# A change to a kernel

A Trainium2 kernel in raw Bass. Each change is traced through the code before it is run; then its result is given, and at the end why.

## The inputs

From the reference program:

~~~python
D_MODEL = 1024
BATCH = 1
SEQ = 512
DEPTH = 1
LRU_WIDTH = 512
LRU_BLOCKS = 8
LRU_BD = LRU_WIDTH // LRU_BLOCKS
LRU_C = 8.0
CONV_W = 4
DIFF_HEADS = 4
DIFF_HD = 64
DIFF_QBLK = 128
SWA_HEADS = 8
SWA_KV_HEADS = 2
SWA_GROUP = SWA_HEADS // SWA_KV_HEADS
SWA_HD = 64
WINDOW = 128
SWA_BLK = WINDOW
N_BRANCHES = 3
BRANCH_WIDTH = 512
REL_BUCKETS = 32
REL_MAX_DIST = 128
N_ATTN_HEADS = DIFF_HEADS + SWA_HEADS
N_EXPERTS = 32
TOP_K = 4
D_FF = 1024
SWIGLU_LIMIT = 7.0
SWIGLU_ALPHA = 1.702
MOE_BLK = 128
NORM_EPS = 1e-6
NEG_INF = -1e30
IN_SPLITS = (LRU_WIDTH, LRU_WIDTH,
             DIFF_HEADS * 2 * DIFF_HD, DIFF_HEADS * 2 * DIFF_HD, DIFF_HEADS * 2 * DIFF_HD,
             SWA_HEADS * SWA_HD, SWA_KV_HEADS * SWA_HD, SWA_KV_HEADS * SWA_HD,
             N_BRANCHES * D_MODEL)
IN_WIDTH = sum(IN_SPLITS)
DN_HEADS = 8
DN_HEAD_DIM = 64
DN_WIDTH = DN_HEADS * DN_HEAD_DIM
DN_CONV = 3
DN_CHUNK = 64
ATT_GROUPS = ((128, 1), (512, 4), (2048, 16))
N_GROUPS = 3
def setup_inputs(seed=0):
    out = dict(first_inputs(seed))
    for name, value in second_inputs(seed + 1).items():
        if name != "x":
            out[name + "_2"] = value
    return out
def setup_inputs(seed=0):
    import zlib
    import numpy as np
    out = dict(_drawn_inputs(seed))
    spreads = {}
    factors = {'norm_mix': 5.698,
     'norm_ffn': 2.866,
     'conv_b': 3.281,
     'lru_ba': 8.0,
     'lru_bx': 8.0,
     'diff_qnorm': 8.0,
     'diff_knorm': 8.0,
     'diff_lambda': 4.247,
     'diff_subln': 38.121,
     'swa_qnorm': 8.0,
     'swa_knorm': 8.0,
     'swa_sinks': 200.0,
     'b_router': 14.574,
     'b1': 8.0,
     'b2': 42.304,
     'dn_out_norm_w_2': 21.092,
     'attn_q_norm_w_2': 23.759,
     'attn_k_norm_w_2': 22.407,
     'norm2_w_2': 6.488}
    for name, (base, spread) in spreads.items():
        noise = np.random.default_rng([zlib.crc32(name.encode()), seed]).standard_normal(out[name].shape)
        drawn = base * np.exp(spread * noise) if base else spread * noise
        out[name] = jnp.asarray(drawn.astype(out[name].dtype))
    for name, factor in factors.items():
        out[name] = (out[name] * factor).astype(out[name].dtype)
    return out
~~~

## The kernel

This version passes the check below. Parts that the changes do not touch are left out, as marked.

~~~python
from contextlib import ExitStack, contextmanager
import math
import numpy as np
import concourse.bass as bass
from concourse import mybir
F32 = mybir.dt.float32
U32 = mybir.dt.uint32
I32 = mybir.dt.int32
F32R = mybir.dt.float32r
ACT = mybir.ActivationFunctionType
ALU = mybir.AluOpType
AX = mybir.AxisListType
P = 128
T = 512
TT = T // P
D = 1024
DK = D // P
EPS = 1e-6
NEG = -1e30
BW = 512
BC = BW // P
HD = 64
# ... lines 23 to 26 left out
BUCKETS, N_BIAS_HEADS = 32, 12
TOEP = 640
# ... lines 29 to 31 left out
def constants():
# ... lines 33 to 51 left out
    half = slice(0, HD)
# ... lines 53 to 95 left out
    def col(a):
        return np.asarray(a).reshape(-1, P).T
# ... lines 98 to 117 left out
    for name, (_, n) in COLS.items():
# ... lines 119 to 131 left out
def product(nc, out, x, y, start, stop, gives=None):
    first = nc.tensor.matmul(out, x[0], y[0], start=start, stop=False)
    if gives is not None:
        first.then_inc(gives, 1)
    nc.tensor.matmul(out, x[1], y[0], start=False, stop=False)
    return nc.tensor.matmul(out, x[0], y[1], start=False, stop=stop)
class WeightRing:
    def __init__(self, nc, ctx):
# ... lines 140 to 142 left out
        self.used = ctx.enter_context(nc.semaphore("weights_used"))
# ... lines 144 to 147 left out
        self.taken = 0
# ... lines 149 to 175 left out
        for _ in range(n):
# ... lines 177 to 197 left out
    def ahead(self, who, eng, upto):
        end = len(self.units) if self.limit is None else self.limit
        while self.done[who] <= upto and self.done[who] < end:
            t = self.done[who]
            n = self.size(t)
            full, lo = self.buf[:, self.slot(t), 0:n], self.part[:, self.slot(t), 0:n]
            hi = self.part[:, self.hi_slot(t), 0:n]
            if who == "act":
                eng.wait_ge(self.loaded[self.slot(t)], self.landed(t))
                if t - self.base >= self.slots // 2:
                    eng.wait_ge(self.used, t - self.base - self.slots // 2 + 1)
                self.nc.scalar.activation(hi, full, ACT.Copy).then_inc(self.rounded, 1)
            else:
                eng.wait_ge(self.rounded, t - self.base + 1)
                self.nc.vector.tensor_tensor(lo, full, hi, ALU.subtract).then_inc(self.split, 1)
            self.done[who] += 1
    def take(self, pe):
        t = self.taken
        self.taken += 1
        pe.wait_ge(self.split, t - self.base + 1)
        dims = self.units[t][1]
        return self.view(self.part, self.hi_slot(t), dims), self.view(self.part, self.slot(t), dims)
def cols_of(w, k, c0, n=P):
    return w[0][:, k, c0:c0 + n], w[1][:, k, c0:c0 + n]
def build(nc, a, out):
    ctx = ExitStack()
    with ctx:
        dma_ok = ctx.enter_context(nc.allow_non_contiguous_dma(reason="weight tiles are strided"))
        ring = WeightRing(nc, ctx)
        def sb(stack, name, shape, dt=F32):
            return stack.enter_context(nc.sbuf_tensor(name, shape, dt))
# ... lines 229 to 233 left out
        small = sb(ctx, "small", [P, 64])
        ps = ctx.enter_context(nc.psum_tensor("ps", [P, 8, 512], F32))
        K = {}
# ... lines 237 to 240 left out
        ident, head_sum, ones = K["ident"], K["head_sum"], K["ones"]
        def col(name, j=0, n=1):
            base, _ = COLS[name]
            return cols[:, base + j:base + j + n]
        @contextmanager
        def stage(*names):
            with ExitStack() as s:
                sems = [s.enter_context(nc.semaphore(n)) for n in names]
                with nc.Block() as block:
                    yield [block] + sems
                nums = [x.num for x in sems]
                nc.all_engine_barrier(sems_to_clear=range(min(nums), max(nums) + 1))
# ... lines 253 to 257 left out
        ring.slots = 4
        for j in range(2):
            ring.add_pair(wide(w_in, 512 * j), DK, 512, by_rows=False)
        for half in range(2):
# ... lines 262 to 266 left out
        ring.add_pair(wide(w_in, 2560), DK, 512, by_rows=False)
# ... lines 268 to 282 left out
        for src, (rows, n) in up_tiles(0)[0:2]:
# ... lines 284 to 406 left out
        def norm_steps(sems, banks, scale, shift, full, hi, lo):
            summed, rooted, rows_ready, turned, full_ready, odd_ready, hi_ready, lo_ready = sems
# ... lines 409 to 419 left out
            def rows(dve):
# ... lines 421 to 458 left out
        x_flat = x_tok[:, :, :].rearrange("p t d -> p (t d)")
# ... lines 460 to 475 left out
        rel_bias, rows = bias_room[0:BUCKETS, 5376:5376 + N_BIAS_HEADS], bias_room[0:N_BIAS_HEADS, 5504:5504 + TOEP]
        half = TOEP // 2
        first_unit = ring.taken
# ... lines 479 to 655 left out
        def attention(units, stats, s_buf, p_turned):
# ... lines 657 to 663 left out
            with stage("scores_ready", "scores_read", "maxima_ready", "exps_ready", "probs_ready", "turned", "turned_read",
# ... lines 665 to 720 left out
                def _(dve):
# ... lines 722 to 730 left out
                    for i in range(N + 3):
# ... lines 732 to 739 left out
                            nc.vector.tensor_tensor(s, seg_view(s_bank[i % 2], u), u["bias"], ALU.add).then_inc(scores_read, 1)
# ... lines 741 to 752 left out
                        if 1 <= i <= N:
# ... lines 754 to 756 left out
                            sums, recip = stats[:, 1, at_[k]:at_[k + 1]], stats[:, 2, at_[k]:at_[k + 1]]
# ... lines 758 to 911 left out
        def stream(hT, elements, batches, units, order, sq, factors, v_turn, stats, s_buf, p_turned, sub=None, merge=None, side=None, lse_of=None, mods=None):
            N = len(units)
            first_unit = ring.taken
# ... lines 915 to 934 left out
            with stage("group_ready", "bank_free0", "bank_free1", "squared", "summed", "rooted", "factors_ready", "spread_ready",
# ... lines 936 to 993 left out
                def _(pe):
# ... lines 995 to 1024 left out
                    def sums(b):
# ... lines 1026 to 1264 left out
                def _(dve):
                    sinks_seen = [0]
                    def sums(b):
# ... lines 1268 to 1293 left out
                        nc.vector.scalar_tensor_tensor(sub["rows"][h], sub["rows"][h], sub["gain"], ps[:, 2, :], ALU.mult, ALU.mult).then_inc(subbed, 1)
# ... lines 1295 to 1366 left out
                    def sums_to_lse():
                        dve.wait_ge(logs_ready, 1)
                        for g in range(3):
                            def by_head(x):
                                if g == 0:
                                    return x.rearrange("p (t h) -> p t h", t=TT)
                                return x.rearrange("p (c q t) -> p t c q", c=BC, q=2)
# ... lines 1374 to 1408 left out
                        nc.vector.tensor_scalar(sub["gain"], col("diff_subln"), 1.0 - LAMBDA_INIT, None, ALU.mult)
# ... lines 1410 to 1480 left out
        for pair in range(2):
# ... lines 1482 to 1488 left out
        elements.append(dict(kind="v", unit=7, part=0, ends=1, dst=sv, tokens=natural))
# ... lines 1490 to 1533 left out
        def merge_branches(hT, sources, mergedT, sig, gated):
            NB = len(sources)
            first_unit = ring.taken
# ... lines 1537 to 1604 left out
        def project_out(srcT, gate, load_x=None, more=()):
            full, hi, lo = srcT
            first_unit = ring.taken
# ... lines 1608 to 1705 left out
        with stage(*NORM, "tables_loaded", "first_rounded", "hf_even", "hf_odd", "h_turned", "h_ready", "h_stored", "turned_logits", "logits_copied",
# ... lines 1707 to 1758 left out
                nc.tensor.matmul(ps[:, 1, 0:E * TT + E], K["before"], chosen[:, :, :].rearrange("p t e -> p (t e)"), start=True, stop=False)
# ... lines 1760 to 1772 left out
            def _(act):
# ... lines 1774 to 1779 left out
                for k in range(0, DK, 2):
                    act.wait_ge(norm_turned, k + 1)
                    nc.scalar.activation(hfT[:, k, :], ps[:, k % 4, :], ACT.Identity, scale=mod_cols[:, 32 + k:33 + k],
                                         bias=mod_cols[:, 24 + k:25 + k]).then_inc(hf_even, 1)
# ... lines 1784 to 1900 left out
        def experts_pass(rounds, prefetched, sems, joined):
# ... lines 1902 to 1904 left out
            class Turn:
# ... lines 1906 to 1917 left out
                def half(self, o):
# ... lines 1919 to 1956 left out
            (hot_ready, table_ready, table_read, x_turned, xg_rounded, xg_ready, up_read,
             glu_ready, act_ready, hidden_ready, turned, hid_rounded, hid_ready, y_read, y_free,
             b1_loaded, b1_rounded, b1_ready, w_rounded, w_split, b2_summed, b2_added, used, *loaded) = sems
# ... lines 1960 to 1962 left out
            def on_sync(sp):
# ... lines 1964 to 1966 left out
                def load_tile(t, o, src, dims):
                    q, slot, _, _ = t.half(o)
                    if not (t.first and prefetched):
                        sp.wait_ge(used, q + (free0 - 6))
                    room = ring.buf[:, 2 * slot:2 * slot + 2, :].rearrange("p s n -> p (s n)").rearrange("p (a b) -> p a b", a=dims[0])
                    sp.dma_start(room, src).then_inc(loaded[slot], 16)
                def prologue(t):
                    if rounds:
                        sp.wait_ge(used, t.q0 + free0)
                    load_b1(0)
                    if prefetched:
                        for o in (0, 2):
                            sp.nop().then_inc(loaded[t.half(o)[1]], 16)
                def turn(t):
# ... lines 1981 to 1990 left out
                    if t.more:
                        sp.wait_ge(used, t.half(0)[0] + (1 + free0))
# ... lines 1993 to 1995 left out
            def on_gpsimd(pool):
# ... lines 1997 to 2004 left out
                def one_round(r):
# ... lines 2006 to 2009 left out
                    def freed(e):
                        pool.wait_ge(y_stored[e % 2], 8 * E * r + 16 * (e // 2 + 1) + before)
                        pool.nop().then_inc(y_free, 1)
# ... lines 2013 to 2020 left out
                with when_needed(pool):
# ... lines 2022 to 2024 left out
                    pool.nop().then_inc(x_turned, 2)
                    pool.nop().then_inc(y_free, 2)
                    for r in range(max(rounds, 1)):
                        one_round(r)
            def on_tensor(pe):
# ... lines 2030 to 2034 left out
                def up(t):
# ... lines 2036 to 2040 left out
                    for k in range(DK):
# ... lines 2042 to 2048 left out
                        last.then_inc(used, 1)
                def down(t):
# ... lines 2051 to 2053 left out
                    for m in range(4):
# ... lines 2055 to 2064 left out
                        last.then_inc(used, 1)
# ... lines 2066 to 2088 left out
                def turn(t):
# ... lines 2090 to 2099 left out
                    if not t.last:
                        pe.wait_ge(xg_ready, t.i + 2 if t.more else t.i + 1)
                        for s in range(2):
# ... lines 2103 to 2105 left out
                            last.then_inc(turned, 1)
                with when_needed(pe):
                    if not prefetched:
                        nc.tensor.nop().then_inc(used, 8)
                    each_turn(pe, prologue, turn)
            def on_scalar(act):
                def round_half(t, o):
                    h = t.half(o)
                    act.wait_ge(loaded[h[1]], t.landed(o))
                    act.wait_ge(used, h[0] + (free0 - 3))
# ... lines 2116 to 2124 left out
                def read_out(t):
                    buf = 1 - t.parity
                    act.wait_ge(y_free, t.i)
                    act.wait_ge(used, t.half(3 if t.last else 11)[0] + (1 + free0))
                    nc.scalar.activation(y_out[:, buf, :], ps[:, 6:8, :].rearrange("p b n -> p (b n)"), ACT.Copy).then_inc(y_read, 1)
                def prologue(t):
# ... lines 2131 to 2134 left out
                    else:
                        act.nop().then_inc(w_rounded, 4)
                    round_inputs(t.i + 1)
                def turn(t):
                    if not t.first:
                        for s in range(2):
                            act.wait_ge(turned, t.i * 2 + (s - 1))
                            nc.scalar.activation(hid_hi[:, 4 * s:4 * s + 4, :],
                                                 ps[:, 4 + s, :].rearrange("p (c n) -> p c n", c=4), ACT.Copy).then_inc(hid_rounded, 1)
                    if not t.last:
# ... lines 2145 to 2148 left out
                        for s in range(2):
                            act.wait_ge(glu_ready, t.i * 2 + (s + 1))
                            half = slice(512 * s, 512 * s + 512)
                            nc.scalar.activation(glu[:, half], glu[:, half], ACT.Gelu_apprx_sigmoid).then_inc(act_ready, 1)
# ... lines 2153 to 2159 left out
                with when_needed(act):
# ... lines 2161 to 2163 left out
                    act.nop().then_inc(y_read, 1)
                    each_turn(act, prologue, turn)
            def on_vector(dve):
# ... lines 2167 to 2207 left out
                def turn(t):
# ... lines 2209 to 2214 left out
                    if not t.last:
# ... lines 2216 to 2219 left out
                        dve.wait_ge(used, t.half(7)[0] + (1 + free0))
                        for s in range(2):
                            pairs = ps[:, 2 * s:2 * s + 2, :].rearrange("p b (n two) -> p b n two", two=2)
                            half = slice(512 * s, 512 * s + 512)
# ... lines 2224 to 2232 left out
                        for s in range(2):
                            half = slice(512 * s, 512 * s + 512)
# ... lines 2235 to 2255 left out
        with stage(*pass_sems, *[f"late_{n}" for n in pass_sems], *[f"late_tiles_loaded{n}" for n in range(4)], "joined",
                   "first_rows", "second_rows", "third_rows", *[f"last_rows{t}" for t in range(TT)], "second_added", "x_ready", "tiles_loaded") as (
                block, *sems):
            n = len(pass_sems)
            joined, first_rows, second_rows, third_rows, *last_rows, second_added, x_ready, tiles_loaded = sems[2 * n + 4:]
            of_pass = experts_pass(0, True, sems[0:n] + ring.loaded[0:4], joined)
            of_rounds = experts_pass(T // P - 1, False, sems[n:2 * n + 4], joined)
            halves_used = sems[n - 1]
# ... lines 2264 to 2300 left out
            def _(dve):
# ... lines 2302 to 2307 left out
                for j, rows in ((1, second_rows), (2, third_rows)):
                    dve.wait_ge(rows, 16)
# ... lines 2310 to 2334 left out
        ring.limit = None
# ... lines 2336 to 2341 left out
        h1T = (h1T_hi, h1T_lo)
        dn_out, dn_out_part = twin(nc, ctx, "dn_out", [P, TT, BW])
        dn = ctx.enter_context(ExitStack())
        k_tok = sb(dn, "k_tok", [P, TT, BW])
        v_tok = sb(dn, "v_tok", [P, TT, BW])
# ... lines 2347 to 2349 left out
        g_cum = sb(dn, "g_cum", [P, TT, 16])
# ... lines 2351 to 2355 left out
        q_rinv = sb(dn, "q_rinv", [P, TT, 8])
# ... lines 2357 to 2370 left out
        first_unit = ring.taken
        x_mid = nc.dram_tensor("x_mid", (T, D), F32).ap()
        with stage(*NORM, "x_stored", "ab_loaded", "w_ab_rounded", "w_ab_ready", "abT_ready", "abT_read", "ab_ready", "ab_biased", "ab_exp", "g_ready", "cum_ready",
# ... lines 2374 to 2380 left out
            norm_root, norm_factors, norm_rows, norm_turn, norm_to_hi, norm_to_lo = norm_steps(
                norm_sems, (2, 3, 4, 5), lambda k: col("norm1", k), None, None, *h1T)
# ... lines 2383 to 2393 left out
            def _(pe):
                def sums(n):
                    pe.wait_ge(squared, n + 1)
# ... lines 2397 to 2400 left out
                    last.then_inc(sums_ready, 1)
                def turn(n):
# ... lines 2403 to 2410 left out
                    last.then_inc(turned, 1)
# ... lines 2412 to 2427 left out
                for n in range(2, 12):
# ... lines 2429 to 2436 left out
                    if n == 11:
                        pe.wait_ge(group_ready, n + 1)
                        nc.tensor.nop().then_inc(ring.used, 1)
# ... lines 2440 to 2444 left out
                    if n == 4:
# ... lines 2446 to 2451 left out
                        for q in range(2):
                            rows = slice(HD * q, HD * q + HD)
# ... lines 2454 to 2474 left out
            def _(act):
# ... lines 2476 to 2483 left out
                for n in range(12):
# ... lines 2485 to 2506 left out
                    nc.scalar.activation(dst_of[n], dst_of[n], ACT.Silu).then_inc(silued, 1)
                    if n < 8:
                        if n >= 4:
                            act.wait_ge(sums_ready, n - 3)
                        act.wait_ge(silued, n + 1)
                        nc.scalar.activation(scratch_a[:, n % 4, :], dst_of[n], ACT.Square).then_inc(squared, 1)
                    if n == 10:
                        act.wait_ge(sums_ready, 8)
                        nc.scalar.activation(norms, ps[:, 7, 0:64].rearrange("p (t a h) -> p t a h", t=TT, a=2), ACT.Sqrt, bias=col("eps"))\
                            .then_inc(norms_root, 1)
                        for t in range(2):
                            act.wait_ge(turned, t + 1)
                            nc.scalar.activation(k_tok[:, t, :], ps[:, 4 + t % 2, :], ACT.Copy).then_inc(turned_k, 1)
                for t in range(2, 4):
                    act.wait_ge(turned, t + 1)
                    nc.scalar.activation(k_tok[:, t, :], ps[:, 4 + t % 2, :], ACT.Copy).then_inc(turned_k, 1)
            @block.vector
            def _(dve):
# ... lines 2525 to 2576 left out
                for q in range(2):
                    rows = slice(HD * q, HD * q + HD)
# ... lines 2579 to 2581 left out
                for t in range(TT):
                    dve.wait_ge(turned, 5 + t)
                    nc.vector.tensor_tensor(v_tok[:, t, :].rearrange("p (h v) -> p h v", h=8),
                                            ps[:, 4 + t % 2, :].rearrange("p (h v) -> p h v", h=8),
                                            norms[:, t, 1, :].unsqueeze(2).to_broadcast([P, 8, HD]), ALU.mult).then_inc(turned_v, 1)
                ring.ahead("dve", dve, first_unit + 6)
        room = [arena[:, 512 * n:512 * n + 512] for n in range(16)]
        heads = lambda x: x.rearrange("p (h i) -> p h i", h=8)
        pairs = lambda x: x.rearrange("p (c q i) -> p q c i", c=BC, q=2)
        spread = lambda x: x.unsqueeze(2).to_broadcast([P, 8, HD])
        along = lambda x: x.unsqueeze(1).to_broadcast([P, 8, HD])
# ... lines 2593 to 2595 left out
        u_of = room[14:16]
        more = sb(dn, "delta_more", [P, 9, 512])
        k_dec = [more[:, n, :] for n in range(2)]
# ... lines 2599 to 2614 stand in the diff
                for tick in range(TICKS * TT + SKEW + 20):
                    for d in (1, 0) if tick % TICKS < SKEW else (0, 1):
                        m, k = divmod(tick - SKEW * d, TICKS)
                        if 0 <= m < TT:
                            step(d, m, tile_of(d, m), k)
                    for n, at in enumerate((23, 26, 28, 31)):
                        m, rest = divmod(tick - at, TICKS)
                        if rest == 0 and 0 <= m < TT:
                            turn(m, n // 2, n % 2)
# ... lines 2624 to 2629 stand in the diff
                    at = lambda h: slice(HD * h, HD * h + HD)
                    if k == 0:
                        pe.wait_ge(gc_ready[d], m + 1)
                        if m:
                            pe.wait_ge(uw_read[d], m)
                        nc.tensor.matmul(ps[:, b0, :], head_sum, aT[d], start=True, stop=True).then_inc(rows_ready[d], 1)
                    elif k == 1:
                        pe.wait_ge(rows_read[d], m + 1)
                        for c in range(BC):
                            for p in range(2):
                                for q in range(2):
                                    kk = kT[halves[p], c, tok(q)]
                                    nc.tensor.matmul(ps[halves[q], b0 + p, HD * c:HD * c + HD], kk, kk, start=True, stop=True)
# ... lines 2643 to 2648 stand in the diff
                        for h in range(8):
# ... lines 2650 to 2655 stand in the diff
                        if l == 1:
                            pe.wait_ge(t0_copied[d], m + 1)
                        else:
                            pe.wait_ge(t_ready[d], 4 * m + l - 1)
                        for h in range(8):
                            for q in range(2):
                                last = nc.tensor.matmul(ps[halves[q], b0, at(h)], joined[d][halves[q], at(h)], t_sb[d][halves[q], at(h)],
                                                        start=True, stop=True)
                        last.then_inc(x_ready[d], 1)
                    elif k in (5, 7, 9, 11, 13):
# ... lines 2666 to 2668 left out
                        if l < 5:
                            for h in range(8):
                                for q in range(2):
                                    last = nc.tensor.matmul(ps[halves[q], b0, at(h)], tT[d][halves[q], at(h)], x_sb[d][halves[q], at(h)],
                                                            start=True, stop=True)
                            last.then_inc(d_ready[d], 1)
                        for h in range(8):
                            for q in range(2):
                                last = nc.tensor.matmul(ps[halves[q], b1, at(h)], x_sb[d][halves[q], at(h)], tT[d][halves[q], at(h)],
# ... lines 2678 to 2683 stand in the diff
                            for c in range(BC):
                                for p in range(2):
                                    h = 2 * c + p
                                    last = nc.tensor.matmul(ps[halves[p], b1, 256 * q + HD * c:256 * q + HD * c + HD], kbg[d][halves[q], at(h)],
                                                            tT[d][halves[q], at(h)], start=True, stop=True)
                            return last
                        turned_w(0).then_inc(w_half[d], 1)
                        for h in range(8):
                            for q in range(2):
                                nc.tensor.matmul(ps[halves[q], b0, at(h)], tT[d][halves[q], at(h)], v_tok[halves[q], t, at(h)], start=True, stop=True)
                        pe.wait_ge(w_half[d], m + 1)
                        turned_w(1).then_inc(uw_ready[d], 1)
                def turn(m, n, part):
                    chunk = (n, 1 - n)
                    i = 2 * m + n
                    if part == 0:
                        for d in range(2):
                            pe.wait_ge(uw_read[d], m + 1)
                        if i:
                            pe.wait_ge(s_ready, i)
                            pe.wait_ge(o_read, i)
                        else:
                            pe.wait_ge(state_ready, 1)
                        for c in range(BC):
                            for p in range(2):
                                for d in range(2):
                                    t, q = tile_of(d, m), chunk[d]
                                    s = state4[halves[p], d, c, :]
                                    nc.tensor.matmul(ps[halves[q], 4 + p, HD * c:HD * c + HD], wT[d][halves[p], c, HD * q:HD * q + HD], s,
                                                     start=True, stop=True)
                                    last = nc.tensor.matmul(ps[halves[q], 4 + p, 256 + HD * c:256 + HD * c + HD],
                                                            qT[halves[p], c, P * t + HD * q:P * t + HD * q + HD], s, start=True, stop=True)
                        last.then_inc(ws_ready, 1)
                    else:
                        pe.wait_ge(v_ready, i + 1)
                        if n == 0:
                            pe.wait_ge(k_dec_ready, 2 * m + 2)
                        for c in range(BC):
# ... lines 2722 to 2728 stand in the diff
                        for h in range(8):
                            for d in range(2):
                                q, x = chunk[d], slice(HD * h, HD * h + HD)
                                last = nc.tensor.matmul(ps[halves[q], 4, x], qkT[m % 2][d][halves[q], x], v_new[halves[q], x], start=True, stop=True)
                        last.then_inc(o_two_ready, 1)
                each_tick(step, turn)
            @block.gpsimd
            def _(pool):
                def cumulate(d, m):
                    t = tile_of(d, m)
                    nc.gpsimd.tensor_tensor(heads(aT[d]), spread(g_tok[:, t, 8 * d:8 * d + 8]), along(cum_c[:, d, :]), ALU.mult)\
# ... lines 2740 to 2744 left out
                def step(d, m, t, k):
# ... lines 2746 to 2750 left out
                    if k in (2, 4, 6, 8, 10):
# ... lines 2752 to 2756 left out
                        nc.gpsimd.tensor_tensor(heads(joined[d]), heads(aT[d]), along(joins_c[:, 6 * d + l, :]), ALU.mult)\
                            .then_inc(joined_ready[d], 1)
                    if k == 11 and m + 1 < TT:
                        pool.wait_ge(joined_ready[d], 5 * m + 5)
                        cumulate(d, m + 1)
# ... lines 2762 to 2767 stand in the diff
                            pool.wait_ge(updated, 2 * m)
                        for d in range(2):
                            t = tile_of(d, m)
                            nc.gpsimd.tensor_tensor(heads(k_dec[d]), heads(k_tok[:, t, :]), spread(gain_rest[:, t, 8 * d:8 * d + 8]), ALU.mult)\
                                .then_inc(k_dec_ready, 1)
                nc.gpsimd.memset(state, 0.0).then_inc(state_ready, 1)
# ... lines 2774 to 2778 left out
            def _(act):
                def step(d, m, t, k):
                    b0, b1 = 2 * d, 2 * d + 1
                    if k == 0:
                        e = qkT[m % 2][d]
                        act.wait_ge(rows_read[d], m + 1)
                        nc.scalar.activation(e, e, ACT.Exp).then_inc(exp_ready[d], 1)
# ... lines 2786 to 2791 stand in the diff
                        nc.scalar.activation(x_sb[d], ps[:, b0, :], ACT.Copy).then_inc(x_copied[d], 1)
                    elif k == 14:
                        act.wait_ge(uw_ready[d], m + 1)
                        if m:
                            act.wait_ge(v_ready, 2 * m)
                        for q in range(2):
                            nc.scalar.activation(u_of[q if d == 0 else 1 - q][halves[q], :], ps[halves[q], b0, :], ACT.Copy)
# ... lines 2799 to 2804 stand in the diff
                def step(d, m, t, k):
                    b0, b1 = 2 * d, 2 * d + 1
                    e = qkT[m % 2][d]
                    if k == 0:
                        dve.wait_ge(gm_ready[d], m + 1)
                        dve.wait_ge(rows_ready[d], m + 1)
                        if m >= 2:
                            dve.wait_ge(o_two_ready, 2 * m - 2)
                        nc.vector.tensor_tensor(e, ps[:, b0, :], joined[d], ALU.add).then_inc(rows_read[d], 1)
                    elif k == 1:
                        gram = ps[:, b0:b0 + 2, :].rearrange("p b (x c i) -> p x b c i", x=2, c=BC)
                        dve.wait_ge(exp_ready[d], m + 1)
                        nc.vector.tensor_tensor(heads(e), heads(e), spread(gain_k[:, t, 8 * d:8 * d + 8]), ALU.mult)
                        dve.drain()
                        dve.wait_ge(gram_ready[d], m + 1)
                        nc.vector.tensor_tensor(pairs(aT[d]), pairs(e), gram[:, 0], ALU.mult)
                        dve.drain().then_inc(at_ready[d], 1)
                        nc.vector.tensor_tensor(heads(tT[d]), heads(aT[d]), along(joins_c[:, 6 * d, :]), ALU.mult)
# ... lines 2823 to 2828 stand in the diff
                            dve.wait_ge(d_ready[d], 4 * m + l)
                            nc.vector.tensor_tensor(t_sb[d], t_sb[d], ps[:, b0, :], ALU.subtract).then_inc(t_ready[d], 1)
                        dve.wait_ge(dt_ready[d], 5 * m + l)
                        nc.vector.tensor_tensor(tT[d], tT[d], ps[:, b1, :], ALU.subtract).then_inc(tt_ready[d], 1)
                def turn(m, n, part):
                    i = 2 * m + n
                    pair = ps[:, 4:6, :].rearrange("p b (x c v) -> p x b c v", x=2, c=BC)
                    if part == 0:
                        dve.wait_ge(ws_ready, i + 1)
                        nc.vector.tensor_tensor(pairs(v_new), pairs(u_of[n]), pair[:, 0], ALU.subtract).then_inc(v_ready, 1)
                        gain = e_out[:, n, m, :].rearrange("p (c q) -> p q c", q=2).unsqueeze(3).to_broadcast([P, 2, BC, HD])
                        nc.vector.tensor_tensor(pairs(o_one), pair[:, 1], gain, ALU.mult).then_inc(o_one_read, 1)
                        for d in range(2):
                            t, q = tile_of(d, m), (n, 1 - n)[d]
                            nc.vector.tensor_tensor(state4[:, d], state4[:, d], e_total[:, t, q, d, :].unsqueeze(2).to_broadcast([P, BC, HD]), ALU.mult)
                        dve.drain()
# ... lines 2845 to 2851 stand in the diff
                                t, q = tile_of(d, m), (n, 1 - n)[d]
                                last = nc.vector.tensor_tensor(dn_out[halves[q], t, :], o_one[halves[q], :], ps[halves[q], 4, :], ALU.add)
                            last.then_inc(o_read, 1)
                        else:
                            nc.vector.tensor_tensor(o_one, o_one, ps[:, 4, :], ALU.add).then_inc(o_read, 1)
                            dve.drain()
                            for d in range(2):
                                t, q = tile_of(d, m), (n, 1 - n)[d]
# ... lines 2860 to 2932 stand in the diff
        stats2 = sb(att, "stats2", [P, 3, 96])
        lse = sb(att, "lse", [P, 3, TT, 8])
        late_room = sb(att, "late_room", [P, 2560])
# ... lines 2936 to 2946 left out
        for g in range(3):
# ... lines 2948 to 2963 left out
            for c in range(BC):
# ... lines 2965 to 2967 left out
                rows = [slice(HD * p, HD * p + HD) for p in range(2)]
# ... lines 2969 to 3006 left out
        with stage(*NORM, "pads_ready", "up_ready", "raw_ready", "convolved", "gates_ready", "hidden_ready") as (
                block, *norm_sems, pads_ready, up_ready, raw_ready, convolved, gates_ready, hidden_ready):
            norm_lo = norm_sems[-1]
            norm_root, norm_factors, norm_rows, norm_turn, norm_to_hi, norm_to_lo = norm_steps(
                norm_sems, (4, 5, 6, 7), lambda k: col("norm2", k), None, None, *h1T)
# ... lines 3012 to 3015 left out
            def _(pe):
# ... lines 3017 to 3038 left out
                nc.tensor.nop().then_inc(ring.used, 1)
            @block.scalar
            def _(act):
                def silu(j):
                    act.wait_ge(convolved, 2 * j + 1)
                    nc.scalar.activation(conv2[:, j % 4, 0, :], conv2[:, j % 4, 0, :], ACT.Silu).then_inc(gates_ready, 1)
# ... lines 3045 to 3089 left out
        with stage("hid_rounded", "hid_split", "down_ready", "rows_ready", "stored") as (
                block, hid_rounded, hid_split, down_ready, rows_ready, stored):
            @block.tensor
            def _(pe):
                for j in range(ND):
# ... lines 3095 to 3104 left out
                    if j < ND - 1:
                        last.then_inc(ring.used, 1)
            @block.scalar
            def _(act):
                for j in range(ND):
                    if j >= 4:
                        act.wait_ge(ring.used, first_down - ring.base + j - 3)
# ... lines 3112 to 3114 left out
            def _(dve):
# ... lines 3116 to 3120 left out
                for t in range(TT):
                    dve.wait_ge(down_ready, t + 1)
                    nc.vector.tensor_tensor(x_tok[:, t, :], x_tok[:, t, :], ps[:, 2 * t:2 * t + 2, :].rearrange("p b n -> p (b n)"),
                                            ALU.add).then_inc(rows_ready, 1)
            @block.sync
            def _(sp):
                ring.load(sp, ND)
                for t in range(TT):
                    sp.wait_ge(rows_ready, t + 1)
# ... lines 3130 to 3132 left out
def host_arrays(i):
# ... lines 3134 to 3147 left out
    heads = np.arange(8)[:, None, None]
# ... lines 3149 to 3165 left out
~~~

## The check

Each version is built for the chip and then run in the instruction-level simulator with its race detector on. The run must end, and the outputs must be finite and agree with the reference within bounds. A version can fail by a data race, a semaphore race, a deadlock, NaN or inf, wrong values, a read of memory that it has not written, or a refusal by the build. The simulator fills memory that was never written with NaN and refuses most reads of bytes that still belong to an earlier tile.

## Change 1, to the kernel above

~~~diff
--- before.py
+++ after.py
@@ -2599,16 +2599,18 @@
         qkT = [[more[:, 2 + 2 * x + d, :] for d in range(2)] for x in range(2)]
         state, v_new, o_one = more[:, 6, :], more[:, 7, :], more[:, 8, :]
         state4 = state.rearrange("p (d c v) -> p d c v", d=2, c=BC)
+        z = x_flat[:, 0:2048].rearrange("p (t n) -> p t n", t=TT)
+        z_unit = ring.taken
         per_unit = ["gc_ready", "gm_ready", "rows_ready", "rows_read", "exp_ready", "gram_ready", "at_ready", "qk_ready", "tt_ready",
                     "joined_ready", "t0_ready", "t0_copied", "t_ready", "x_ready", "x_copied", "d_ready", "dt_ready", "kbg_ready", "w_half", "uw_ready", "uw_read"]
         TICKS, SKEW = 16, 0
         with stage(*[f"{n}{d}" for n in per_unit for d in range(2)], "k_dec_ready", "ws_ready", "v_ready", "o_one_read", "updated", "o_two_ready",
-                   "s_ready", "o_read", "state_ready") as sems:
+                   "s_ready", "o_read", "state_ready", "z_ready", "z_read", "z_silued") as sems:
             block = sems[0]
             (gc_ready, gm_ready, rows_ready, rows_read, exp_ready, gram_ready, at_ready, qk_ready, tt_ready, joined_ready, t0_ready, t0_copied,
              t_ready, x_ready, x_copied, d_ready, dt_ready, kbg_ready, w_half, uw_ready, uw_read) = \
                 [sems[1 + 2 * n:3 + 2 * n] for n in range(len(per_unit))]
-            (k_dec_ready, ws_ready, v_ready, o_one_read, updated, o_two_ready, s_ready, o_read, state_ready) = sems[1 + 2 * len(per_unit):]
+            (k_dec_ready, ws_ready, v_ready, o_one_read, updated, o_two_ready, s_ready, o_read, state_ready, z_ready, z_read, z_silued) = sems[1 + 2 * len(per_unit):]
             def tile_of(d, m):
                 return m if d == 0 else TT - 1 - m
             def each_tick(step, turn):
@@ -2624,6 +2626,17 @@
             halves = [slice(0, HD), slice(HD, P)]
             @block.tensor
             def _(pe):
+                w_z = []
+                def z_half(m, half):
+                    if half == 0 and m:
+                        pe.wait_ge(z_read, m)
+                    if m == 0:
+                        w_z.append(ring.take(pe))
+                    for k in range(4):
+                        c = 4 * half + k
+                        last = product(nc, ps[:, 7, :], cols_of(h1T, c, P * m), cols_of(w_z[half], k, 0, 512), c == 0, c == DK - 1)
+                    if half == 1:
+                        last.then_inc(z_ready, 1)
                 def step(d, m, t, k):
                     b0, b1 = 2 * d, 2 * d + 1
                     tok = lambda q: slice(P * t + HD * q, P * t + HD * q + HD)
@@ -2643,6 +2656,8 @@
                                     last = nc.tensor.matmul(ps[halves[q], b0 + p, 256 + HD * c:256 + HD * c + HD], kk, qT[halves[p], c, tok(q)],
                                                             start=True, stop=True)
                         last.then_inc(gram_ready[d], 1)
+                        if d == 1:
+                            z_half(m, 0)
                     elif k == 3:
                         pe.wait_ge(tt_ready[d], 6 * m + 1)
                         pe.wait_ge(qk_ready[d], m + 1)
@@ -2650,6 +2665,8 @@
                             for q in range(2):
                                 last = nc.tensor.matmul(ps[halves[q], b0, at(h)], tT[d][halves[q], at(h)], eye_c[halves[q], :], start=True, stop=True)
                         last.then_inc(t0_ready[d], 1)
+                        if d == 0:
+                            z_half(m, 1)
                     elif k in (4, 6, 8, 10, 12):
                         l = k // 2 - 1
                         pe.wait_ge(joined_ready[d], 5 * m + l)
@@ -2678,6 +2695,10 @@
                                                         start=True, stop=True)
                         last.then_inc(dt_ready[d], 1)
                     elif k == 14:
+                        if d == 0 and m == TT - 1:
+                            pe.wait_ge(z_ready, TT)
+                            for _ in range(2):
+                                nc.tensor.nop().then_inc(ring.used, 1)
                         pe.wait_ge(tt_ready[d], 6 * m + 6)
                         pe.wait_ge(kbg_ready[d], m + 1)
                         def turned_w(q):
@@ -2722,7 +2743,7 @@
                             for p in range(2):
                                 for d in range(2):
                                     q, h = chunk[d], slice(HD * (2 * c + p), HD * (2 * c + p) + HD)
-                                    last = nc.tensor.matmul(ps[halves[p], 6 + d, HD * c:HD * c + HD], k_dec[d][halves[q], h], v_new[halves[q], h],
+                                    last = nc.tensor.matmul(ps[halves[p], 5 + d, HD * c:HD * c + HD], k_dec[d][halves[q], h], v_new[halves[q], h],
                                                             start=True, stop=True)
                         last.then_inc(updated, 1)
                         pe.wait_ge(o_one_read, i + 1)
@@ -2762,6 +2783,11 @@
                     if k == 12 and m + 1 < TT:
                         pool.wait_ge(x_ready[d], 5 * m + 5)
                         limit(d, m + 1)
+                    if k == 12 and m == TT - 1:
+                        pool.wait_ge(z_silued, 1 + d)
+                        for x in ((1, 2), (0, 3))[d]:
+                            nc.gpsimd.tensor_tensor(heads(z[:, x, :]), heads(z[:, x, :]),
+                                                    col("dn_out_norm", 0, HD).unsqueeze(1).to_broadcast([P, 8, HD]), ALU.mult)
                 def turn(m, n, part):
                     if n == 0 and part == 0:
                         if m:
@@ -2786,6 +2812,13 @@
                     elif k == 3:
                         act.wait_ge(t0_ready[d], m + 1)
                         nc.scalar.activation(t_sb[d], ps[:, b0, :], ACT.Copy).then_inc(t0_copied[d], 1)
+                        if d == 1:
+                            act.wait_ge(z_ready, m + 1)
+                            nc.scalar.activation(z[:, m, :], ps[:, 7, :], ACT.Copy).then_inc(z_read, 1)
+                    elif k == 9 and m == TT - 1:
+                        act.wait_ge(z_read, TT)
+                        pair = (slice(1, 3), slice(0, 4, 3))[d]
+                        nc.scalar.activation(z[:, pair, :], z[:, pair, :], ACT.Silu).then_inc(z_silued, 1)
                     elif k in (4, 6, 8, 10, 12):
                         l = k // 2 - 1
                         act.wait_ge(x_ready[d], 5 * m + l)
@@ -2799,6 +2832,7 @@
                         nc.scalar.activation(wT[d].rearrange("p c (q i) -> p q c i", q=2), ps[:, b1, :].rearrange("p (q c i) -> p q c i", q=2, c=BC),
                                              ACT.Copy)
                         act.drain().then_inc(uw_read[d], 1)
+                ring.ahead("act", act, z_unit + 1)
                 each_tick(step, lambda m, n, part: None)
             @block.vector
             def _(dve):
@@ -2823,6 +2857,8 @@
                         dve.drain()
                         nc.vector.tensor_tensor(heads(tT[d]), along(eye_c), heads(tT[d]), ALU.subtract).then_inc(tt_ready[d], 1)
                         nc.vector.tensor_tensor(pairs(e), pairs(e), gram[:, 1], ALU.mult).then_inc(qk_ready[d], 1)
+                        if d == 0 and m == 0:
+                            ring.ahead("dve", dve, z_unit + 1)
                     elif k in (5, 7, 9, 11, 13):
                         l = (k - 3) // 2
                         if l < 5:
@@ -2845,7 +2881,7 @@
                     else:
                         dve.wait_ge(updated, i + 1)
                         nc.vector.tensor_tensor(state4.rearrange("p d c v -> p d (c v)"), state4.rearrange("p d c v -> p d (c v)"),
-                                                ps[:, 6:8, 0:256], ALU.add).then_inc(s_ready, 1)
+                                                ps[:, 5:7, 0:256], ALU.add).then_inc(s_ready, 1)
                         dve.wait_ge(o_two_ready, i + 1)
                         if m < 2:
                             for d in range(2):
@@ -2860,73 +2896,55 @@
                                 nc.vector.tensor_tensor(dn_out[halves[q], t, :], dn_out[halves[q], t, :], o_one[halves[q], :], ALU.add)
                             dve.drain()
                 each_tick(step, turn)
-        z = k_tok
-        flat = dn_out[:, :, :].rearrange("p t n -> p (t n)")
-        by_head = flat.rearrange("p (h v) -> p h v", v=HD)
-        rows = v_tok[:, :, :].rearrange("p t n -> p (t n)")
-        rows_by_head = rows.rearrange("p (h v) -> p h v", v=HD)
-        q_gain_flat = q_rinv[:, :, :].rearrange("p t h -> p (t h)")
+        by_head = lambda x: x.rearrange("p t (h v) -> p t h v", h=8)
+        tile_pairs = (slice(1, 3), slice(0, 4, 3))
+        tiles_in_order = (1, 2, 0, 3)
+        sums, roots = (small[:, 32 * n:32 * n + 32].rearrange("p (t h) -> p t h", t=TT) for n in range(2))
+        q_gain_2 = g_cum[:, :, 0:8]
         first_unit = ring.taken
-        with stage("z_ready", "z_read", "sums_ready", "rooted", "rows_ready", "turned") as (
-                block, z_ready, z_read, sums_ready, rooted, rows_ready, turned):
+        with stage("squared", "sums_ready", "rooted", "rows_ready", "turned") as (
+                block, squared, sums_ready, rooted, rows_ready, turned):
             @block.sync
             def _(sp):
                 ring.load(sp, 2)
             @block.tensor
             def _(pe):
-                for half in range(2):
-                    w = ring.take(pe)
-                    for t in range(TT):
-                        for k in range(4):
-                            c = 4 * half + k
-                            last = product(nc, ps[:, t, :], cols_of(h1T, c, P * t), cols_of(w, k, 0, 512), c == 0, c == DK - 1)
-                        if half == 1:
-                            last.then_inc(z_ready, 1)
-                    if half == 0:
-                        last.then_inc(ring.used, 1)
-                for t in range(TT):
-                    pe.wait_ge(rows_ready, t + 1)
+                for n, t in enumerate(tiles_in_order):
+                    pe.wait_ge(rows_ready, n + 1)
                     for c in range(BC):
-                        last = nc.tensor.transpose(ps[:, 4 + t, P * c:P * c + P], v_tok[:, t, P * c:P * c + P], ident)
+                        last = nc.tensor.transpose(ps[:, 4 + n, P * c:P * c + P], v_tok[:, t, P * c:P * c + P], ident)
                     last.then_inc(turned, 1)
-                    if t == 0:
-                        pe.wait_ge(turned, 1)
-                        nc.tensor.nop().then_inc(ring.used, 1)
             @block.scalar
             def _(act):
-                ring.ahead("act", act, first_unit + 1)
+                for pair in tile_pairs:
+                    nc.scalar.activation(v_tok[:, pair, :], dn_out[:, pair, :], ACT.Square).then_inc(squared, 1)
                 act.wait_ge(sums_ready, 1)
-                nc.scalar.activation(small[:, 32:64], small[:, 0:32], ACT.Sqrt, scale=1.0 / HD, bias=col("eps")).then_inc(rooted, 1)
-                ring.ahead("act", act, first_unit + 2)
-                for t in range(TT):
-                    act.wait_ge(z_ready, t + 1)
-                    nc.scalar.activation(z[:, t, :], ps[:, t, :], ACT.Silu).then_inc(z_read, 1)
-                for t in range(TT):
-                    act.wait_ge(turned, t + 1)
-                    nc.scalar.activation(dn_out[:, :, P * t:P * t + P], ps[:, 4 + t, :].rearrange("p (c n) -> p c n", c=BC), ACT.Copy)
+                nc.scalar.activation(roots, sums, ACT.Sqrt, scale=1.0 / HD, bias=col("eps")).then_inc(rooted, 1)
+                ring.ahead("act", act, first_unit)
+                for n, t in enumerate(tiles_in_order):
+                    act.wait_ge(turned, n + 1)
+                    act.wait_ge(rows_ready, TT)
+                    nc.scalar.activation(dn_out[:, :, P * t:P * t + P], ps[:, 4 + n, :].rearrange("p (c n) -> p c n", c=BC), ACT.Copy)
             @block.vector
             def _(dve):
-                ring.ahead("dve", dve, first_unit + 1)
-                nc.vector.tensor_tensor(rows, flat, flat, ALU.mult)
+                gain = q_rinv[:, :, :]
+                nc.vector.tensor_tensor(q_gain_2, gain, gain, ALU.mult)
+                nc.vector.tensor_tensor(z[:, tile_pairs[0], :], z[:, tile_pairs[0], :], dn_out[:, tile_pairs[0], :], ALU.mult)
+                for n, pair in enumerate(tile_pairs):
+                    dve.wait_ge(squared, n + 1)
+                    nc.vector.tensor_reduce(sums[:, pair, :], by_head(v_tok[:, pair, :]), AX.X, ALU.add)
                 dve.drain()
-                nc.vector.tensor_reduce(small[:, 0:32], rows_by_head, AX.X, ALU.add)
+                nc.vector.tensor_tensor(sums, sums, q_gain_2, ALU.mult).then_inc(sums_ready, 1)
+                nc.vector.tensor_tensor(z[:, tile_pairs[1], :], z[:, tile_pairs[1], :], dn_out[:, tile_pairs[1], :], ALU.mult)
+                dve.wait_ge(rooted, 1)
+                nc.vector.reciprocal(roots, roots)
                 dve.drain()
-                nc.vector.tensor_tensor(small[:, 0:32], small[:, 0:32], q_gain_flat, ALU.mult)
+                nc.vector.tensor_tensor(roots, roots, gain, ALU.mult)
                 dve.drain()
-                nc.vector.tensor_tensor(small[:, 0:32], small[:, 0:32], q_gain_flat, ALU.mult).then_inc(sums_ready, 1)
-                dve.wait_ge(rooted, 1)
-                nc.vector.reciprocal(small[:, 32:64], small[:, 32:64])
-                dve.drain()
-                nc.vector.tensor_tensor(small[:, 32:64], small[:, 32:64], q_gain_flat, ALU.mult)
-                dve.drain()
-                nc.vector.tensor_tensor(rows_by_head, by_head, small[:, 32:64].unsqueeze(2).to_broadcast([P, 32, HD]), ALU.mult)
-                dve.drain()
-                nc.vector.tensor_tensor(rows_by_head, rows_by_head, col("dn_out_norm", 0, HD).unsqueeze(1).to_broadcast([P, 32, HD]), ALU.mult)
-                dve.drain()
-                ring.ahead("dve", dve, first_unit + 2)
-                for t in range(TT):
-                    dve.wait_ge(z_read, t + 1)
-                    nc.vector.tensor_tensor(v_tok[:, t, :], v_tok[:, t, :], z[:, t, :], ALU.mult).then_inc(rows_ready, 1)
+                for t in tiles_in_order:
+                    nc.vector.tensor_tensor(v_tok[:, t, :].rearrange("p (h v) -> p h v", h=8), z[:, t, :].rearrange("p (h v) -> p h v", h=8),
+                                            roots[:, t, :].unsqueeze(2).to_broadcast([P, 8, HD]), ALU.mult).then_inc(rows_ready, 1)
+                ring.ahead("dve", dve, first_unit)
         dn.close()
         att = ctx.enter_context(ExitStack())
         o_g, o_g_part = twin(nc, att, "group_out", [P, 3, BC, T])
~~~

### Trace

1. The diff, hunk by hunk.
 - Names: `z` becomes the first 2048 columns of `x_flat`; `z_unit = ring.taken`; three semaphores are added (`z_ready`, `z_read`, `z_silued`).
 - PE: `z_half` uses PSUM bank 7 and runs at k=1 (d=1) and k=3 (d=0). At k=14 of the last m, PE waits for z and posts two `used` increments.
 - PE `turn`, part 1: the state update moves from banks `6 + d` to `5 + d`, columns 0:256.
 - Pool: the last m at k=12 multiplies z tiles by `dn_out_norm`.
 - ACT: copies bank 7 to z at k=3 (d=1), applies Silu at k=9 of the last m, and calls `ring.ahead` before the ticks.
 - DVE: `ring.ahead` at k=1, d=0, m=0; the state read becomes `ps[:, 5:7, 0:256]`.
 - Next stage: the projection is removed; squares, sums, roots, z times `dn_out`, scaling, transposes and copies are reordered over tiles 1, 2, 0, 3.

2. Semaphore unpacking. `per_unit` has 21 names, so 42 semaphores. The tail then has 12 names in both lists, in the same order. This closes.

3. Do the z weights arrive without a cycle? `SKEW = 0`, so each tick visits d=0 and then d=1. ACT runs `ring.ahead("act", act, z_unit + 1)` before its ticks. DVE splits at k=1, d=0, m=0, after `qk_ready`, which needs only the d=0 gram. PE reaches `z_half(0, 0)` at k=1, d=1, after issuing the d=1 gram; its `take` waits for a split that DVE does not make depend on that PE step. `z_half(0, 1)` at k=3, d=0 comes after `t0_ready[0]`. No cycle is visible. ACT's hi copy for `z_unit + 1` needs the use of `z_unit - 1`, which the earlier stage posts with its nop at `n == 11`. The lines that load these units are left out.

4. Bank 7. At m=0 half 0 starts with `c == 0`, and half 1 continues with c=4 to 7, stopping at 7. Other matmuls issued between the halves go to other banks, so their `start=True` does not clear bank 7. ACT waits `z_ready >= m + 1`, then copies and raises `z_read`. At m=1 PE waits `z_read >= 1`; at m=3 it waits 3. With the update moved, no printed access in this stage but z uses bank 7. ACT's copy is ordered on both sides.

5. Silu and Pool. At m=3, k=9, d=0, ACT waits `z_read >= 4`; the fourth increment came at k=3, d=1, earlier in the same queue. It processes tiles 1 and 2, then d=1 processes 0 and 3. Pool waits 1 and then 2, and multiplies (1, 2) and then (0, 3), so the tiles match. Pool operands are SBUF only. At k=14, PE waits `z_ready >= 4`, which its own m=3 half already posts. No hang follows. Whether `x_tok` is free here depends on omitted lines; nothing printed in this stage uses it otherwise.

6. The moved update. Part 0 on PE writes `ps[halves[q], 4 + p, HD * c:...]` for w·s and `ps[halves[q], 4 + p, 256 + HD * c:...]` for q·s. So banks 4 and 5 each hold w·s in columns 0:256 and q·s in 256:512, over both partition halves. DVE then issues two reads: `pair[:, 0]` into `v_new`, raising `v_ready`, and afterwards `nc.vector.tensor_tensor(pairs(o_one), pair[:, 1], gain, ALU.mult).then_inc(o_one_read, 1)`. `pair` covers `ps[:, 4:6, :]`, so the second read touches columns 256:512 of bank 5 as well.

7. Can PE write bank 5 during that second read? Part 1 on PE is, in order: `pe.wait_ge(v_ready, i + 1)`; for n=0 `pe.wait_ge(k_dec_ready, 2 * m + 2)`; the update matmuls to `ps[halves[p], 5 + d, ...]`; `last.then_inc(updated, 1)`; and only then `pe.wait_ge(o_one_read, i + 1)`.
 At i=0, `v_ready` reaches 1 when `v_new` is complete, which is the moment DVE goes on to `o_one`. `k_dec_ready` reaches 2 from Pool on a path that does not depend on `o_one`. PE may therefore write bank 5 for d=0, on both partition halves, while DVE reads bank 5 on all partitions.
 At i=1 (n=1) even the `k_dec_ready` wait is absent; `v_ready >= 2` is the only gate. The same holds for i=7.

8. Does disjointness of columns close it? The written columns are 0:256 and the read ones 256:512, so the bytes do not overlap and `start=True` clears bits, not data. The Trainium skill's PSUM page states that TensorE writing and VectorE reading one bank and quadrant at the same time raises `PSUM_COLLISION`, including at disjoint columns, and that guarding must be by bank and quadrant. The old banks 6 and 7 were apart from banks 4 and 5, so the late `o_one_read` wait was enough for bank 4 alone. With bank 5 it is too late. The suspicion stands: a PSUM bank conflict between PE and DVE.

9. The other side of the update. DVE waits `updated >= i + 1` before reading `ps[:, 5:7, 0:256]`. PE meanwhile writes bank 4 only; the next part 0 writes bank 5 after `s_ready >= i`. Row tiles: for one n the two d use different row halves, but banks 5 and 6, so these two row tiles of one update do not share a bank; the row tile of part 0 in bank 5 is kept apart from the update's by the `v_ready` and `s_ready` waits. These accesses are ordered.

10. The next stage. ACT squares `dn_out` into `v_tok`; DVE waits `squared` 1 and 2 before each reduce. A drain stands between the reduces plus `q_gain_2` and the product. ACT takes the root after `sums_ready`. DVE inverts, drains, multiplies by the gain and drains again, which also covers both in-place z products, before writing `v_tok`. The v_tok writes follow both squares and both reduces. PE takes tile n after `rows_ready >= n + 1`, in the same tile order as DVE. ACT overwrites `dn_out` only after `rows_ready >= 4`, when both DVE products from `dn_out` are done. Transposes go to banks 4 to 7, one per n. The arithmetic matches the old one: z silued, times norm weights, times `dn_out`, times the scaled reciprocal root. This stage shows no fault.

11. Ranking. The values come out right on paper and no cycle is seen. The fault in step 7 is met in the first turn whose update follows `v_ready` promptly, surely possible from i=1 on, where nothing but `v_ready` gates it. The forecast is a PSUM bank conflict on bank 5 between PE's state update and DVE's `o_one` read. The remaining doubt is whether the checker counts accesses at disjoint columns of one bank.

Verdict before the run: it fails with a data race (chance of passing: 22 in 100).

### Result

The version failed with a data race.

~~~text
PsumBankConflict: PSUM bank conflict (core 0): PE WRITE(ps) and the earlier DVE READ(ps) both use PSUM bank 5, partitions 0-31, and nothing orders them: the earlier instruction is DVE instruction #1608 and engine PE is only synchronized with DVE instructions through #1607.
Prior Instruction I-15114 : DVE TensorTensor out=[dt.float32@delta_more_set+4096:[[4608, 128], [64, 2], [128, 4], [1, 64]]] in=[dt.float32@ps_set+2304:[[4096, 128], [512, 2], [1, 256]], dt.float32@e_out_set+24:[[64, 128], [1, 2], [2, 4], [0, 64]]] op=AluOpType.mult  update:S[o_one_read]++1
Current Instruction I-14364 :  PE Matmult wait:S[k_dec_ready]>=8 out=[dt.float32@ps_set+2560:[[4096, 64], [1, 64]]] in=[dt.float32@delta_more_set+3584:[[4608, 64], [1, 64]], dt.float32@delta_more_set:[[4608, 64], [1, 64]]] start_tensor_calc=True stop_tensor_calc=True tile_size=(64, 64) tile_position=(0, 0) 
~~~

## Trying a fix

Step 7 found it: PE's write at `ps_set+2560` is bank 5, the DVE read from `ps_set+2304` is `pair[:, 1]`, and `k_dec_ready` >= 8 means m=3, n=0. The repair must place the `o_one_read` wait before the update; one shared bank 6 would mix row tiles.

~~~diff
--- before.py
+++ after.py
@@ -2738,4 +2738,5 @@
                     else:
                         pe.wait_ge(v_ready, i + 1)
+                        pe.wait_ge(o_one_read, i + 1)
                         if n == 0:
                             pe.wait_ge(k_dec_ready, 2 * m + 2)
@@ -2747,5 +2748,4 @@
                                                             start=True, stop=True)
                         last.then_inc(updated, 1)
-                        pe.wait_ge(o_one_read, i + 1)
                         for h in range(8):
                             for d in range(2):
~~~

Every update matmul now follows the second DVE read of banks 4 and 5, and the later `o_two_ready` matmuls stay behind the same wait. DVE raises `o_one_read` before it waits for `updated`, so the move closes no cycle, and no count changes. What remains is a second fault that the first one hid, such as the reuse of `x_tok` or the ring's unit counts, which rest on omitted lines. Chance of passing: 87 in 100.

The patched version passed the check.

The pass confirms that the early wait orders bank 5 and that no second fault lay behind it for this check; it was not run on a chip. The patch cures the fault. It gives up the overlap of the d=1 update in bank 6 with the `o_one` read, which needed no wait. Holding back the d=0 matmuls alone is the narrower place to mend. The forecast's doubts about `x_tok` and the ring's counts were guesses at left-out lines.

## Why change 1 failed

The deciding rule is the Trainium skill's PSUM page: different engines must not use one bank and quadrant at once, even at disjoint columns. Before the change, `6 + d` kept the update off banks 4 and 5, so the late wait sufficed for the bank 4 writes after it. By that page a chip raises `PSUM_COLLISION` when the accesses overlap, and colliding reads mostly get wrong data.

The trace in hindsight. Steps 6 and 8 hold and decided it, with the order of waits that step 7 lists.

Step 7 is false for i=0 and i=1, and step 11 in "surely possible from i=1 on". While steps of m+1 still run, PE passes another wait on DVE between the two parts of a turn. For n=0 it is `t_ready[d]` at k=10, which DVE raises at k=9; for n=1 it is `tt_ready[d]` at k=14, which DVE raises at k=13. In DVE's queue both come after the `o_one` read, so turns i=0 to 5 are ordered. With m=3 no steps are left, so only i=6 and i=7 are exposed.

Step 9 is false in "PE meanwhile writes bank 4 only": after part 1 of a turn PE can go on to later ticks, whose steps write banks 0 to 3, and bank 7 for z. Its conclusion about banks 5 and 6 still holds, through `updated` and `s_ready`.

The result settles the doubt in step 11: the checker does count disjoint columns of one bank. The turn reported is an n=0 turn, so the extra `k_dec_ready` wait gives no protection.

Step 3 rested partly on left-out ring lines, step 5 on left-out uses of `x_tok`; the patched version carries both pieces, and the simulator accepts them.

To carry over. When a matmul output moves to another PSUM bank, list every other engine's access to that whole bank and quadrant, including disjoint columns, and check that each of them is ordered against the moved matmuls: an earlier one must end before the first moved matmul, by a wait on it or on a later compute instruction or drain of its engine, and a later one must wait for the last moved matmul; the all-engine barrier between two stages serves for either.
